# A change to a kernel

A Trainium2 kernel in raw Bass. Each change is traced through the code before it is run; then its result is given, and at the end why.

## The inputs

From the reference program:

~~~python
D_MODEL = 1024
BATCH = 1
SEQ = 512
DEPTH = 1
N_META = 16
BLOCK = 128
PAD = BLOCK - N_META
HEAD_DIM = 64
N_HEADS_A = 8
N_KV_A = 2
GROUP_A = N_HEADS_A // N_KV_A
WINDOW = 128
N_HEADS_B = 8
T5_BUCKETS = 32
T5_MAX_DIST = 128
PEER_HEADS = 8
PEER_NKEYS = 128
PEER_EXPERTS = PEER_NKEYS * PEER_NKEYS
PEER_DQ = 256
PEER_TOPK = 16
PEER_CHUNK = 128
LN_EPS = 1e-5
NEG = -1e30
DEEPNORM_ALPHA = (2 * DEPTH) ** 0.25
DEEPNORM_BETA = (8 * DEPTH) ** -0.25
FORGET_BIAS = 3.0
W_QA = N_HEADS_A * HEAD_DIM
W_KA = N_KV_A * HEAD_DIM
W_B = N_HEADS_B * HEAD_DIM
IN_SIZES = (W_QA, W_KA, W_KA, W_B, W_B, W_B, N_HEADS_B, D_MODEL, D_MODEL)
IN_VALUE_COLS = (False, False, True, False, False, True, False, False, False)
IN_COLS = W_QA + 2 * W_KA + 3 * W_B + N_HEADS_B + 2 * D_MODEL
kernel_name = 'hybrid_swa_fox_peer_block'
_drawn_inputs = setup_inputs
def setup_inputs(seed: int = 0) -> dict:
    key = jax.random.key(seed)
    ks = jax.random.split(key, 24)
    f32 = jnp.float32
    D = D_MODEL
    beta = DEEPNORM_BETA
    nrm = lambda k, shape, s: jax.random.normal(k, shape, f32) * s
    x = nrm(ks[0], (BATCH, SEQ, D), 1.0)
    meta_tokens = nrm(ks[1], (N_META, D), 1.0)
    emb_ln_g = 1.0 + nrm(ks[2], (D,), 0.02)
    emb_ln_b = nrm(ks[3], (D,), 0.02)
    rel_bias = nrm(ks[4], (T5_BUCKETS, N_HEADS_A), 0.5)
    in_keys = jax.random.split(ks[5], len(IN_SIZES))
    w_in = jnp.concatenate(
        [nrm(kk, (DEPTH, D, n), D ** -0.5 * (beta if isv else 1.0))
         for kk, n, isv in zip(in_keys, IN_SIZES, IN_VALUE_COLS)], axis=-1)
    b_in = nrm(ks[6], (DEPTH, IN_COLS), 0.02)
    f0 = W_QA + 2 * W_KA + 3 * W_B
    b_in = b_in.at[:, f0:f0 + N_HEADS_B].add(FORGET_BIAS)
    attn_sinks = nrm(ks[7], (DEPTH, N_HEADS_A), 0.5)
    w_pa = nrm(ks[8], (DEPTH, W_QA, D), W_QA ** -0.5 * beta)
    w_pb = nrm(ks[9], (DEPTH, W_B, D), W_B ** -0.5 * beta)
    w_o = nrm(ks[10], (DEPTH, D, D), D ** -0.5 * beta)
    ln1_g = 1.0 + nrm(ks[11], (DEPTH, D), 0.02)
    ln1_b = nrm(ks[12], (DEPTH, D), 0.02)
    peer_wq = nrm(ks[13], (DEPTH, D, PEER_HEADS * PEER_DQ), D ** -0.5)
    peer_subkeys = nrm(ks[14], (DEPTH, PEER_HEADS, 2, PEER_NKEYS, PEER_DQ // 2), (PEER_DQ // 2) ** -0.5)
    peer_u = nrm(ks[15], (DEPTH, PEER_EXPERTS, D), D ** -0.5 * beta)
    peer_v = nrm(ks[16], (DEPTH, PEER_EXPERTS, D), beta)
    ln2_g = 1.0 + nrm(ks[17], (DEPTH, D), 0.02)
    ln2_b = nrm(ks[18], (DEPTH, D), 0.02)
    return {'x': x, 'meta_tokens': meta_tokens, 'emb_ln_g': emb_ln_g, 'emb_ln_b': emb_ln_b,
            'rel_bias': rel_bias, 'w_in': w_in, 'b_in': b_in, 'attn_sinks': attn_sinks,
            'w_pa': w_pa, 'w_pb': w_pb, 'w_o': w_o, 'ln1_g': ln1_g, 'ln1_b': ln1_b,
            'peer_wq': peer_wq, 'peer_subkeys': peer_subkeys, 'peer_u': peer_u, 'peer_v': peer_v,
            'ln2_g': ln2_g, 'ln2_b': ln2_b}
def setup_inputs(seed=0):
    import zlib
    import numpy as np
    out = dict(_drawn_inputs(seed))
    spreads = {}
    factors = {'meta_tokens': 21.143,
     'rel_bias': 3.852,
     'attn_sinks': 64.0,
     'ln2_g': 8.243,
     'ln2_b': 8.334}
    for name, (base, spread) in spreads.items():
        noise = np.random.default_rng([zlib.crc32(name.encode()), seed]).standard_normal(out[name].shape)
        drawn = base * np.exp(spread * noise) if base else spread * noise
        out[name] = __import__('jax').numpy.asarray(drawn.astype(out[name].dtype))
    for name, factor in factors.items():
        out[name] = (out[name] * factor).astype(out[name].dtype)
    return out
~~~

## The kernel

This version passes the check below. Parts that the changes do not touch are left out, as marked.

~~~python
from contextlib import ExitStack
import numpy as np
import concourse.bass as bass
from concourse import mybir
P = 128
D = 1024
SEQ = 512
META = 16
COLS = SEQ + META
HALF = COLS // 2
KT = D // P
NBLK = SEQ // P
HEADS = 8
HD = 64
NKEYS = 128
TOPK = 16
BUCKETS = 32
EPS = 1e-5
ALPHA = 2.0 ** 0.25
NEG = -1e30
LOWEST = -3.0e38
GATE_SCALE = 2.0 ** 15
RING = 4
N_PROJ = 19
N_MERGE = 24
N_OUT = 8
N_PQ = 16
FIRST_MERGE = N_PROJ
N_GATE = 2 * (KT - 1)
UNIT_TILES = 2
FIRST_MIX = FIRST_MERGE + N_GATE
FIRST_OUT = FIRST_MERGE + N_MERGE
FIRST_PQ = FIRST_OUT + N_OUT
FIRST_U = FIRST_PQ + N_PQ
FIRST_V = FIRST_U + NKEYS
UNITS = 2 * NBLK * HEADS
GROUP = 4
NGROUP = NKEYS // GROUP
BGROUP = NGROUP // NBLK
CHUNK = P // (BGROUP // 2 * GROUP)
RANGES = BGROUP // 2 * 2
BRANGE = NKEYS // RANGES
TOP_MARKS = 46
HOT_MARKS = 12
BATCHES = SEQ // CHUNK
F32 = mybir.dt.float32
F32R = mybir.dt.float32r
F16 = mybir.dt.float16
U32 = mybir.dt.uint32
ALU = mybir.AluOpType
ACT = mybir.ActivationFunctionType
AX = mybir.AxisListType
C_ID, C_MASK, C_IOTA, C_IOTA16, C_EPS, C_ONE = 0, 128, 256, 384, 400, 401
C_COLS = 402
class Chain:
    def __init__(self, eng, sem):
        self.eng, self.sem, self.n, self.past = eng, sem, 0, 0
    def mark(self, ins):
        ins.then_inc(self.sem, 1)
        self.n += 1
    def settle(self):
        self.eng.wait_ge(self.sem, self.n + self.past)
    def settle_apart(self, memset, spare):
        self.settle()
        memset(spare, 0.0)
    def link(self, ins):
        self.mark(ins)
        self.settle()
    def loop(self, i, each):
        self.start, self.each, self.past = self.n, each, i * each
    def end(self, times):
        assert self.n - self.start == self.each, (self.n - self.start, self.each)
        self.n = self.start + self.each * times
        self.past = 0
def unit_of(u):
    window = u < UNITS // 2
    n, h = (u % (UNITS // 2)) // HEADS, u % HEADS
    tile, half = (h % 4, h // 4) if window else (h // 2, h % 2)
    return window, n, h, tile, half
def pieces_of(u):
    window, n, _, _, _ = unit_of(u)
    if window:
        return [(0, META, None), (META, P, 0)] if n == 0 else [(0, P, n - 1), (P, P, n)]
    return [(0, META, None)] + [(META + P * b, P, b) for b in range(n + 1)]
def width_of(u):
    c, k, _ = pieces_of(u)[-1]
    return c + k
PAIRED = UNITS // 2
STEPS = [(u, u + 1) for u in range(0, PAIRED, 2)] + [(u,) for u in range(PAIRED, UNITS)]
N_STEPS = len(STEPS)
def placed(s):
    return [(u, i * width_of(u)) for i, u in enumerate(STEPS[s])]
def pieces_at(s):
    return [(u, first + c, keys, b) for u, first in placed(s) for c, keys, b in pieces_of(u)]
def has_meta(s):
    return sum(b is None for _, _, _, b in pieces_at(s))
def tiles_before(s):
    return min(KT * N_GATE, UNIT_TILES * sum(len(x) for x in STEPS[:s]))
def slab_ended(s):
    done, before = tiles_before(s + 1) // KT, tiles_before(s) // KT
    return done - 1 if 0 <= s < N_STEPS and done > before else None
def block_ended(s):
    return STEPS[s][-1] // HEADS if 0 <= s < N_STEPS and STEPS[s][-1] % HEADS == HEADS - 1 else None
def build(nc, x, meta, consts, buckets, outside, norm_cols, b_cols, rel_bias, sinks, w_proj, w_merge, w_out,
          w_pq, subkeys, u_exp, v_exp, norm_rows, out):
    ctx = ExitStack()
    with ctx:
        def sem(name):
            return ctx.enter_context(nc.semaphore(name))
        def place(stack, **specs):
            return [stack.enter_context(nc.sbuf_tensor(n, s, t)) for n, (s, t) in specs.items()]
# ... lines 112 to 124 left out
            late_gates, = place(s, late_gates=([P, N_GATE // 2, SEQ], F32))
        acc, = place(ctx, acc=([P, KT, SEQ], F32))
        with ExitStack() as s:
            xin, xT = place(s, xin=([P, 5, D], F32), xT=([P, 2, COLS], F32))
            stats, mv, rs = place(s, stats=([P, 5, 12], F32), mv=([P, 5, 2], F32), rs=([P, 4, 5], F32))
        with ExitStack() as s:
            vT, logf = place(s, vT=([P, 5, COLS], F32), logf=([HEADS, 6, COLS], F32))
        with ExitStack() as s:
            oT_hi, oT_lo = place(s, oT_hi=([P, 2, 4, SEQ], F32R), oT_lo=([P, 2, 4, SEQ], F32R))
            with ExitStack() as t:
                kaT, qbT, kbT = place(t, kaT=([P, COLS], F32), qbT=([P, 4, SEQ], F32), kbT=([P, 4, COLS], F32))
                vN, vM = place(t, vN=([P, NBLK, 640], F32), vM=([META, 640], F32))
                ckB, cq = place(t, ckB=([P, HEADS, COLS], F32), cq=([P, NBLK, HEADS], F32))
                pexp, pT, pM = place(t, pexp=([P, 2, COLS], F32), pT=([P, 2, SEQ], F32), pM=([META, 2, 2, P], F32))
                nmax, rsum, sexp, snk = place(t, nmax=([P, UNITS], F32), rsum=([P, 2, UNITS], F32),
                                              sexp=([P, UNITS], F32), snk=([P, 2, HEADS], F32))
                with ExitStack() as v:
                    relb, buck, wrow = place(v, relb=([BUCKETS, HEADS], F32), buck=([BUCKETS, 3 * P], F32),
                                             wrow=([HEADS, 2, 3 * P], F32))
                early_gates, = place(t, early_gates=([P, N_GATE // 2, SEQ], F32))
            gate, mix = place(s, gate=([P, 2, 2, SEQ], F32), mix=([P, 2, 2, SEQ], F32))
            m_hi, m_lo = place(s, m_hi=([P, KT, SEQ], F32R), m_lo=([P, KT, SEQ], F32R))
            r_hi, r_lo = place(s, r_hi=([P, 2, SEQ], F32R), r_lo=([P, 2, SEQ], F32R))
        with ExitStack() as s:
            sq_hi, sq_lo, sq, rinv, nw = place(s, sq_hi=([P, 2, SEQ], F32R), sq_lo=([P, 2, SEQ], F32R),
                                               sq=([P, 2, SEQ], F32), rinv=([P, SEQ], F32), nw=([P, 2, SEQ], F32))
        with ExitStack() as s:
            now, keys, best = place(s, now=([P, 2, 2, NKEYS], F32), keys=([P, 2, P], F32), best=([P, P], F32))
            rest, cand, topv, topi, topf = place(
                s, rest=([P, 2 * NKEYS], F32), cand=([P, TOPK * TOPK], F32),
                topv=([P, 2, TOPK], F32), topi=([P, 2, TOPK], U32), topf=([P, 2, TOPK], F32))
            flat, pos, posf, eq = place(s, flat=([P, TOPK], U32), pos=([P, 2, TOPK], U32),
                                        posf=([P, 2, TOPK], F32), eq=([P, 2, TOPK, TOPK], F32))
            gsum, iaT, ibT, gT_hi, gT_lo, iota_h = place(
                s, gsum=([P, 3, HEADS], F32), iaT=([P, P], F16), ibT=([P, P], F16), gT_hi=([P, P], F16),
                gT_lo=([P, P], F16), iota_h=([P, NKEYS, CHUNK], F16))
            hotA, hotB, hotG_hi, hotG_lo = place(
                s, hotA=([P, 2, NKEYS, CHUNK], F16), hotB=([P, NKEYS, CHUNK], F16),
                hotG_hi=([P, 2, NKEYS, CHUNK], F16), hotG_lo=([P, 2, NKEYS, CHUNK], F16))
            gelu, = place(s, gelu=([P, RING, SEQ], F32))
            with ExitStack() as t:
                sk_raw, sk_hi, sk_lo = place(t, sk_raw=([P, 2 * HEADS, NKEYS], F32),
                                             sk_hi=([P, 2 * HEADS, NKEYS], F32R), sk_lo=([P, 2 * HEADS, NKEYS], F32R))
                pq_hi, pq_lo, sc = place(t, pq_hi=([P, 2, SEQ], F32R), pq_lo=([P, 2, SEQ], F32R), sc=([P, 2, SEQ], F32))
            with ExitStack() as t:
                gates, gate_first = place(t, gates=([P, NKEYS, P], F32), gate_first=([P, RING, (NBLK - 1) * P], F32))
            tok, gain_shift = place(s, tok=([P, NBLK, D], F32), gain_shift=([P, 2, D], F32))
            stats2, mv2, rs2 = place(s, stats2=([P, NBLK, 12], F32), mv2=([P, NBLK, 2], F32), rs2=([P, 5, NBLK], F32))
            half_pad, = place(s, half_pad=([P, (NKEYS // 2) * P - (NBLK + 2) * D - NBLK * (12 + 2 + 5)], F32))
            hi_x, lo_x = place(s, hi_x=([P, RING, D], F32R), lo_x=([P, RING, D], F32R))
        with ExitStack() as s:
            gel_in, gate_in, act_t = place(s, gel_in=([P, RING, SEQ], F32), gate_in=([P, RING, SEQ], F32),
                                           act_t=([P, RING, SEQ], F32))
        psS = ctx.enter_context(nc.psum_tensor("psS", [P, 2, 2 * SEQ], F32))
        psT = ctx.enter_context(nc.psum_tensor("psT", [P, 2 * SEQ], F32))
        psO = ctx.enter_context(nc.psum_tensor("psO", [P, 2, SEQ], F32))
        banks = [psS[:, 0, 0:SEQ], psS[:, 0, SEQ:], psS[:, 1, 0:SEQ], psS[:, 1, SEQ:],
                 psT[:, 0:SEQ], psT[:, SEQ:], psO[:, 0, :], psO[:, 1, :]]
        wide = [psS[:, 0, :], psS[:, 1, :], psT[:, :], psO[:, :, :].rearrange("p o q -> p (o q)")]
        w_dram = nc.dram_tensor("w_dram", [P, HEADS, 3 * P], F32).ap()
        c_dram = nc.dram_tensor("c_dram", [HEADS, COLS], F32).ap()
        sc_dram = nc.dram_tensor("sc_dram", [NBLK, P, 2 * HEADS * NKEYS], F32).ap()
        gelu_dram = nc.dram_tensor("gelu_dram", [NKEYS, P, SEQ], F32).ap()
        gates_dram = nc.dram_tensor("gates_dram", [NKEYS, P, SEQ], F32).ap()
        cst_in, bias_in, x_in, keys_in = sem("cst_in"), sem("bias_in"), [sem(f"x_in{t}") for t in range(5)], sem("keys_in")
        landed = [sem(f"landed{r}") for r in range(RING)]
        hi_done, lo_done, slab_used = sem("hi_done"), sem("lo_done"), sem("slab_used")
        std_done, norm_done, turned, xT_done, hT_hi_done, hT_lo_done = (
            sem("std_done"), sem("norm_done"), sem("turned"), sem("xT_done"), sem("hT_hi_done"), sem("hT_lo_done"))
        evacuated = sem("evacuated")
        z_done, soft_done, c_done, c_out, ck_in, c_turned = (
            sem("z_done"), sem("soft_done"), sem("c_done"), sem("c_out"), sem("ck_in"), sem("c_turned"))
# ... lines 197 to 210 left out
        gelu_done, top_done = sem("gelu_done"), sem("top_done")
# ... lines 212 to 215 left out
        last_out = [sem(f"last_out{r}") for r in range(2)]
        hot_done, G_mm, G_act, gates_out = sem("hot_done"), sem("G_mm"), sem("G_act"), sem("gates_out")
        gel_in_s, gate_in_s = [sem(f"gel_in{r}") for r in range(RING)], [sem(f"gate_in{r}") for r in range(RING)]
        vhi_done, vlo_done, act_done, ahi_done, alo_done = (
# ... lines 220 to 223 left out
        act_step, dve_step = sem("act_step"), sem("dve_step")
        block = ctx.enter_context(nc.Block())
        def slab_source(n):
            if n < FIRST_MERGE:
                return w_proj[n]
            if n < FIRST_OUT:
                return w_merge[n - FIRST_MERGE]
            if n < FIRST_PQ:
                return w_out[n - FIRST_OUT]
            if n < FIRST_U:
                return w_pq[n - FIRST_PQ]
            return u_exp[n - FIRST_U]
        def landed_wait(eng, n, i=0, per=0):
            eng.wait_ge(landed[n % RING], 16 * (n // RING + 1) + i * (16 * per // RING))
        def load(sp, n, source, i=0, per=0):
            if n >= RING:
                sp.wait_ge(lo_done, n - RING + 1 + i * per)
            sp.dma_start(raw[:, n % RING, :], source).then_inc(landed[n % RING], 16)
        def split_hi(act, n, i=0, per=0, done=hi_done):
            landed_wait(act, n, i, per)
            if n >= RING:
                act.wait_ge(slab_used, n - RING + 1 + i * per)
            nc.scalar.activation(hi[:, n % RING, :], raw[:, n % RING, :], ACT.Copy).then_inc(done, 1)
        def split_lo(dve, n, i=0, per=0):
            dve.wait_ge(hi_done, n + 1 + i * per)
            nc.vector.tensor_tensor(lo[:, n % RING, :], raw[:, n % RING, :], hi[:, n % RING, :].bitcast(F32),
                                    ALU.subtract).then_inc(lo_done, 1)
        def output_parts(slot):
            if slot < RING:
                return hi[:, (FIRST_V + slot) % RING, :], lo[:, (FIRST_V + slot) % RING, :]
            return hi_x[:, slot - RING, :], lo_x[:, slot - RING, :]
        def split_product(out_ap, w_h, w_l, x_h, x_l, start, stop):
            nc.tensor.matmul(out_ap, w_h, x_l, start=start, stop=False)
            nc.tensor.matmul(out_ap, w_l, x_h, start=False, stop=False)
            return nc.tensor.matmul(out_ap, w_h, x_h, start=False, stop=stop)
        def slab_parts(slot, k):
            return hi[:, slot, k * P:(k + 1) * P], lo[:, slot, k * P:(k + 1) * P]
        def store_gates(eng, t, first, sem_out):
            bs = bass.ds(first, BRANGE)
            eng.dma_start(gates_dram[bs, :, t * P:(t + 1) * P].rearrange("b a c -> a b c"),
                          gates[:, bs, :]).then_inc(sem_out, 16)
        def gate_input(v):
            half = N_GATE // 2
            return early_gates[:, v, :] if v < half else late_gates[:, v - half, :]
        AHEAD = 3
        def wait_at(eng, semaphore, first, per, i):
            if not isinstance(i, int) or first + per * i > 0:
                eng.wait_ge(semaphore, first + per * i)
        def exp_count(s):
            return sum(2 if unit_of(u)[0] else 1 for step in STEPS[:s + 1] for u in step)
        def meta_count(s):
            return sum(has_meta(t) > 0 for t in range(s + 1))
        @block.sync
        def _(sp):
# ... lines 278 to 305 left out
            for j in range(GROUP):
                sp.wait_ge(gelu_done, NKEYS - GROUP + j + 1)
                sp.dma_start(gelu_dram[NKEYS - GROUP + j], gelu[:, j, :]).then_inc(gelu_out[j], 16)
            sp.wait_ge(G_act, BATCHES)
            def load_tiles(b, j, i, cols=SEQ):
                sp.wait_ge(act_done, j - RING + 1 + RING * i)
                sp.dma_start(gel_in[:, j, :], gelu_dram[b]).then_inc(gel_in_s[j], 16)
                sp.dma_start(gate_in[:, j, 0:cols], gates_dram[b][:, 0:cols]).then_inc(gate_in_s[j], 16)
            def load_group(i, cols=SEQ):
                for j in range(GROUP):
                    sp.wait_ge(vlo_done, i * GROUP + (j - RING + 1))
                    sp.dma_start(raw[:, (FIRST_V + j) % RING, :],
                                 v_exp[i * GROUP + j]).then_inc(landed[(FIRST_V + j) % RING], 16)
                    load_tiles(i * GROUP + j, j, i, cols)
# ... lines 320 to 331 left out
        def _(pool):
            pool.wait_ge(w_done, 1)
            pool.dma_start(w_dram.rearrange("q h m -> h q m"),
                           wrow[:, 0, :].unsqueeze(1).to_broadcast([HEADS, P, 3 * P])).then_inc(w_stored, 16)
            pool.wait_ge(w_stored, 16)
            skewed = bass.AP(w_dram.tensor, P - 1, [[3 * P * HEADS - 1, P], [3 * P, HEADS], [1, 2 * P]])
# ... lines 338 to 347 left out
            for k in range(KT):
                pool.wait_ge(hT_lo_done, KT + k + 1)
                nc.gpsimd.tensor_scalar(acc[:, k, :], acc[:, k, :], ALPHA, None, ALU.mult).then_inc(scaled, 1)
            for q in range(N_PQ):
                pool.wait_ge(sc_done, q + 1)
# ... lines 353 to 356 left out
            def load_now(t, h, r):
                pool.dma_start(now[:, r, :, :].rearrange("p s k -> p (s k)"),
                               sc_dram[t][:, bass.ds(h * 2 * NKEYS, 2 * NKEYS)]).then_inc(now_in[r], 16)
# ... lines 360 to 373 left out
        def _(act):
# ... lines 375 to 387 left out
            for n in range(N_PROJ):
                split_hi(act, n + AHEAD)
                if n == 1:
                    act.wait_ge(z_done, 1)
                    own.link(nc.scalar.activation(logf[:, 1, :], logf[:, 0, :], ACT.Abs))
                    own.link(nc.scalar.activation(logf[:, 2, :], logf[:, 1, :], ACT.Exp, scale=-1.0))
                    nc.scalar.activation(logf[:, 3, :], logf[:, 2, :], ACT.Ln, bias=one[0:HEADS, :]).then_inc(soft_done, 1)
# ... lines 395 to 492 left out
            def split_first_hi(v):
                split_hi(act, FIRST_V + v, done=vhi_done)
            def expert_step(j, i, block=None, before_gelu=None, stored=None):
# ... lines 496 to 508 left out
                if block is not None:
                    first = block * BGROUP + BGROUP // 2
                    act.wait_ge(G_mm, (i - first) * GROUP + (block * (P // CHUNK) + j + 1))
                    src = (psT[:, :], psO[:, :, :].rearrange("p o q -> p (o q)"))[j % 2]
                    nc.scalar.activation(gates[:, :, bass.ds((i - first) * (GROUP * CHUNK) + j * CHUNK, CHUNK)],
                                         src.rearrange("p (c b) -> p b c", c=CHUNK), ACT.Copy,
                                         scale=1.0 / GATE_SCALE).then_inc(G_act, 1)
            def gate_exp(t):
                act.wait_ge(less_done, t + 1)
                nc.scalar.activation(best[:, :], best[:, :], ACT.Exp).then_inc(g_exp_done, 1)
# ... lines 519 to 521 left out
            for t in range(NBLK):
# ... lines 523 to 532 left out
                act.wait_ge(idx_turned, t + 1)
                nc.scalar.activation(gT_hi[:, :], banks[5][:, 0:P], ACT.Copy, scale=GATE_SCALE).then_inc(gT_hi_done, 1)
                for r in range(2):
                    act.wait_ge(sc_out[r], 16 * N_PQ // 2)
# ... lines 537 to 541 left out
                if t == NBLK - 1:
                    for j in range(GROUP):
                        expert_step(j, end - 1, t)
                act.wait_ge(G_act, (t + 1) * (P // CHUNK))
            def weigh(j, g, par):
                slot = par * GROUP + j
                if not (isinstance(g, int) and g == 0):
                    act.wait_ge(landed[(FIRST_V + j) % RING], 16 * ((FIRST_V + j) // RING + 1) + g * 16)
                    wait_at(act, v_mm, -KT, KT, g)
                    nc.scalar.activation(output_parts(slot)[0], raw[:, (FIRST_V + j) % RING, :], ACT.Copy).then_inc(vhi_done, 1)
                act.wait_ge(act_done, g * GROUP + (j + 1))
                nc.scalar.activation(hT_hi[:, slot, 0:SEQ], act_t[:, j, :], ACT.Copy).then_inc(ahi_done, 1)
# ... lines 554 to 572 left out
        def _(dve):
            own = Chain(dve, dve_step)
            V = nc.vector
            def newton(y, var, t1):
                own.link(V.tensor_tensor(t1, y, y, ALU.mult))
                own.link(V.scalar_tensor_tensor(t1, var, EPS, t1, ALU.add, ALU.mult))
                own.link(V.tensor_scalar(t1, t1, -0.5, 1.5, ALU.mult, ALU.add))
                own.link(V.tensor_tensor(y, y, t1, ALU.mult))
            own.link(V.memset(mv[:, :, :], 1.0))
            for t in range(NBLK + 1):
                rows = P if t < NBLK else META
# ... lines 584 to 588 left out
            own.settle()
            own.link(V.tensor_copy(rs[:, 1, :], mv[:, :, 1]))
            dve.wait_ge(cst_in, 48)
            V.tensor_copy(rs[:, 2, :], mv[:, :, 0]).then_inc(norm_done, 1)
            dve.wait_ge(std_done, 1)
            own.link(V.reciprocal(rs[:, 3, :], rs[:, 0, :]))
            newton(rs[:, 3, :], rs[:, 1, :], rs[:, 2, :])
            for t in range(NBLK + 1):
                rows = P if t < NBLK else META
                V.tensor_scalar(xin[0:rows, t, :], xin[0:rows, t, :], mv[0:rows, t, 0:1], rs[0:rows, 3, t:t + 1],
                                ALU.subtract, ALU.mult).then_inc(norm_done, 1)
            for k in range(KT):
                dve.wait_ge(xT_done, k + 1)
# ... lines 602 to 604 left out
                if k < AHEAD:
                    split_lo(dve, k)
            V.tensor_scalar(mean_of[:, :], ident, 0.0, 1.0 / D, ALU.mult, ALU.add).then_inc(mean_set, 1)
            dve.wait_ge(bias_in, 64)
            dve.wait_ge(w_mm, 1)
            V.tensor_tensor(wrow[:, 0, :], psO[0:HEADS, 0, 0:3 * P], wrow[:, 1, :], ALU.add).then_inc(w_done, 1)
            own.link(V.tensor_scalar(snk[:, 1, :], snk[:, 0, :], -1.0, None, ALU.mult))
            for n in range(N_PROJ):
                split_lo(dve, n + AHEAD)
                dve.wait_ge(slab_used, n + 1)
                bias = bcol[:, n:n + 1]
                def halves(v):
                    return v.rearrange("p (b c) -> p b c", b=2)
# ... lines 618 to 623 left out
                if 1 <= n <= 4 or 7 <= n <= 10:
                    dst = (qaT[:, n - 1, :] if n <= 4 else qbT[:, n - 7, :])
                    V.tensor_scalar(dst, psS[:, n % 2, 0:SEQ], bias, HD ** -0.5, ALU.add, ALU.mult).then_inc(evacuated, 1)
                else:
                    dst = kaT[:, :] if n == 5 else vT[:, 0, :] if n == 6 else (
                        kbT[:, n - 11, :] if n <= 14 else vT[:, n - 14, :])
                    if n == 5 or 11 <= n <= 14:
                        V.tensor_scalar(dst[:, 0:META], ps[:, 1, HALF - META:], bias, None, ALU.add)
                        V.tensor_scalar(dst[:, META:META + HALF], ps[:, 0, :], bias, None, ALU.add)
                        V.tensor_scalar(dst[:, META + HALF:], ps[:, 1, 0:HALF - META], bias, None,
                                        ALU.add).then_inc(evacuated, 1)
                    else:
                        V.tensor_scalar(halves(dst), ps, bias, None, ALU.add).then_inc(evacuated, 1)
                if n == 3:
                    dve.wait_ge(soft_done, 1)
                    own.mark(V.memset(logf[:, 1, :], 1.0))
                    own.link(V.tensor_tensor(logf[:, 4, :], logf[:, 4, :], logf[:, 3, :], ALU.subtract))
                    own.link(V.tensor_tensor_scan(logf[:, 5, SEQ:COLS], logf[:, 1, SEQ:COLS], logf[:, 4, SEQ:COLS],
                                                  0.0, ALU.mult, ALU.add))
                    V.tensor_tensor_scan(logf[:, 5, 0:SEQ], logf[:, 1, 0:SEQ], logf[:, 4, 0:SEQ],
                                         logf[:, 5, COLS - 1:COLS], ALU.mult, ALU.add).then_inc(c_done, 1)
                if n == 8:
                    dve.wait_ge(c_turned, 1)
                    own.link(V.tensor_copy(cq[:, :, :].rearrange("p n h -> p (n h)"), psO[:, 1, 0:NBLK * HEADS]))
            dve.wait_ge(biasA_in, 16)
            dve.wait_ge(ck_in, 16)
            for s in range(N_STEPS + 4):
# ... lines 651 to 653 left out
                def sum_done():
                    if last_step:
                        dve.wait_ge(exp_done, exp_count(s - 1))
                        if unit_of(u0)[0]:
                            r0 = rsum[:, 0, u0:u1]
                            own.mark(V.tensor_tensor(r0, r0, sexp[:, u0:u1], ALU.add))
                def invert_sum():
                    if last_step:
                        own.mark(V.reciprocal(rsum[:, 1, u0:u1], rsum[:, 0, u0:u1]))
                if s < N_STEPS:
                    u, count = STEPS[s][0], len(STEPS[s])
                    window, n, h, tile, half = unit_of(u)
                    L = width_of(u)
                    S = psS[:, s % 2, 0:count * L].rearrange("p (g k) -> p g k", g=count)
                    dve.wait_ge(s_mm, s + 1)
                    if window:
                        own.mark(V.tensor_tensor(S, S, biasA[:, h:h + count, 2 * P - L:2 * P], ALU.add))
                        sum_done()
                        own.settle()
                        own.mark(V.tensor_reduce(nmax[:, u:u + count], S, AX.X, ALU.max, negate=True))
                        invert_sum()
                        own.settle()
                        V.tensor_tensor(nmax[:, u:u + count], nmax[:, u:u + count], snk[:, 1, h:h + count],
                                        ALU.min).then_inc(nmax_done, 1)
                    else:
# ... lines 679 to 683 left out
                        own.mark(V.tensor_tensor(S[:, :, L - P:L], S[:, :, L - P:L],
                                                 mask.unsqueeze(1).to_broadcast([P, count, P]), ALU.add))
                        invert_sum()
                        own.settle()
                        V.tensor_reduce(nmax[:, u:u + count], S, AX.X, ALU.max, negate=True).then_inc(nmax_done, 1)
                else:
                    sum_done()
# ... lines 691 to 693 left out
                if last_step:
                    for v, first in placed(s - 1):
                        probs = pexp[:, (s - 1) % 2, first:first + width_of(v)]
                        ins = V.tensor_scalar(probs, probs, rsum[:, 1, v:v + 1], None, ALU.mult)
                    ins.then_inc(p_done, 1)
                v = slab_ended(s)
# ... lines 700 to 707 left out
            for m in range(KT):
# ... lines 709 to 715 left out
                for j in range(2):
                    own.mark(V.tensor_tensor(mix[:, m % 2, j, :], banks[4 + 2 * (m % 2) + j], gate[:, m % 2, j, :], ALU.mult))
                own.settle()
                V.tensor_tensor(mix[:, m % 2, 0, :], mix[:, m % 2, 0, :], mix[:, m % 2, 1, :], ALU.add).then_inc(mix_done, 1)
# ... lines 720 to 722 left out
            for m in range(KT):
                split_lo(dve, FIRST_OUT + m + AHEAD)
                own.link(V.tensor_tensor(acc[:, m, :], hT_hi[:, m, 0:SEQ].bitcast(F32), hT_lo[:, m, 0:SEQ].bitcast(F32),
                                         ALU.add))
                dve.wait_ge(slab_used, FIRST_OUT + m + 1)
                V.scalar_tensor_tensor(acc[:, m, :], acc[:, m, :], ALPHA, psS[:, m % 2, 0:SEQ],
                                       ALU.mult, ALU.add).then_inc(r_done, 1)
                dve.wait_ge(r_hi_done, m + 1)
                if m >= 2:
# ... lines 732 to 744 left out
            dve.wait_ge(sd_done, 1)
            own.link(V.reciprocal(rinv[:, :], nw[:, 0, :]))
            newton(rinv[:, :], banks[5], nw[:, 1, :])
            for k in range(KT + 1):
                if k < KT:
                    V.scalar_tensor_tensor(acc[:, k, :], acc[:, k, :], ncol[:, 2 * KT + k:2 * KT + k + 1], rinv[:, :],
                                           ALU.mult, ALU.mult).then_inc(gained, 1)
                if k >= 1:
                    dve.wait_ge(hT_hi_done, KT + k)
# ... lines 754 to 764 left out
            def top_half(part, r, unit, loads):
                cols = bass.ds(unit * TOPK, TOPK)
                if part == 0:
# ... lines 768 to 773 left out
                        own.mark(V.max_index(topi[:, p, 0:8], topv[:, p, 0:8], now[:, r, p, :]))
                        own.mark(V.match_replace(rest[:, p * NKEYS:(p + 1) * NKEYS], topv[:, p, 0:8], now[:, r, p, :], LOWEST))
                    own.settle_apart(V.memset, spare[:, :])
                    for p in range(2):
                        own.mark(V.max(topv[:, p, 8:16], rest[:, p * NKEYS:(p + 1) * NKEYS]))
                    own.settle_apart(V.memset, spare[:, :])
                    for p in range(2):
                        own.mark(V.max_index(topi[:, p, 8:16], topv[:, p, 8:16], rest[:, p * NKEYS:(p + 1) * NKEYS]))
                    own.link(V.tensor_tensor(cand[:, :].rearrange("p (a b) -> p a b", a=TOPK),
                                             topv[:, 0, :].unsqueeze(2).to_broadcast([P, TOPK, TOPK]),
                                             topv[:, 1, :].unsqueeze(1).to_broadcast([P, TOPK, TOPK]), ALU.add))
                    own.mark(V.tensor_copy(topf[:, :, :], topi[:, :, :]))
                    own.mark(V.max(topv[:, 0, 0:8], cand[:, :]))
                if part == 1:
                    own.settle_apart(V.memset, spare[:, :])
                    own.mark(V.max_index(flat[:, 0:8], topv[:, 0, 0:8], cand[:, :]))
                    own.mark(V.match_replace(rest[:, :], topv[:, 0, 0:8], cand[:, :], LOWEST))
                    own.settle_apart(V.memset, spare[:, :])
                    own.mark(V.max(topv[:, 0, 8:16], rest[:, :]))
                    own.settle_apart(V.memset, spare[:, :])
                    own.mark(V.max_index(flat[:, 8:16], topv[:, 0, 8:16], rest[:, :]))
                    own.link(V.tensor_copy(best[:, cols], topv[:, 0, :]))
                    own.mark(V.tensor_single_scalar(pos[:, 0, :], flat[:, :], 4, ALU.logical_shift_right))
                    own.link(V.tensor_single_scalar(pos[:, 1, :], flat[:, :], TOPK - 1, ALU.bitwise_and))
                    own.link(V.tensor_copy(posf[:, :, :], pos[:, :, :]))
                    whole = [P, 2, TOPK, TOPK]
                    own.link(V.tensor_tensor(eq[:, :, :, :], posf[:, :, :].unsqueeze(3).to_broadcast(whole),
                                             iota16.unsqueeze(1).unsqueeze(1).to_broadcast(whole), ALU.is_equal))
                    own.link(V.tensor_tensor(eq[:, :, :, :], eq[:, :, :, :], topf[:, :, :].unsqueeze(2).to_broadcast(whole),
                                             ALU.mult))
                    V.tensor_reduce(keys[:, :, cols], eq[:, :, :, :], AX.X, ALU.add).then_inc(top_done, 1)
            def hot(q, toks, r):
                wait_at(dve, G_mm, -1, 1, q)
                def spread(v):
                    return v[:, toks].unsqueeze(1).to_broadcast([P, NKEYS, CHUNK])
                own.mark(V.tensor_tensor(hotA[:, r], spread(iaT), iota_h[:, :, :], ALU.is_equal))
                own.link(V.tensor_tensor(hotB[:, :, :], spread(ibT), iota_h[:, :, :], ALU.is_equal))
                own.mark(V.tensor_tensor(hotG_hi[:, r], hotB[:, :, :], spread(gT_hi), ALU.mult))
                V.tensor_tensor(hotG_lo[:, r], hotB[:, :, :], spread(gT_lo), ALU.mult).then_inc(hot_done, 1)
                dve.wait_ge(hot_done, q + 1)
            def split_first_lo(v):
                wh, wl = output_parts(v)
                dve.wait_ge(vhi_done, v + 1)
                V.tensor_tensor(wl, raw[:, (FIRST_V + v) % RING, :], wh.bitcast(F32), ALU.subtract).then_inc(vlo_done, 1)
            def top_group(i, t):
                for j in range(GROUP):
                    split_lo(dve, FIRST_U + j + AHEAD, i, GROUP)
                    k = i - t * BGROUP
                    top_half(j % 2, j // 2, k * 2 + j // 2, k + (t * HEADS // 2 + 1))
            def hot_group(i, t):
                k = i - (t * BGROUP + BGROUP // 2)
                for j in range(GROUP):
                    if isinstance(i, int) and GROUP * i + j + AHEAD >= NKEYS:
                        split_first_lo(GROUP * i + j + AHEAD - NKEYS)
                    else:
                        split_lo(dve, FIRST_U + j + AHEAD, i, GROUP)
                    hot(k * GROUP + (t * (P // CHUNK) + j), bass.ds(k * (GROUP * CHUNK) + j * CHUNK, CHUNK), j % 2)
            for c in range(CHUNK):
                own.mark(V.tensor_copy(iota_h[:, :, c], cst[:, C_IOTA:C_IOTA + P]))
            own.settle()
            for t in range(NBLK):
                start, mid, end = BGROUP * t, BGROUP * t + BGROUP // 2, BGROUP * (t + 1)
                if t == 0:
                    top_group(0, 0)
                    start = 1
                with dve.Fori(start, mid) as i:
                    own.loop(i - start, TOP_MARKS)
                    top_group(i, t)
                    own.end(mid - start)
                dve.wait_ge(top_done, HEADS * (t + 1))
                b3 = best[:, :].rearrange("p (u k) -> p u k", k=TOPK)
                own.link(V.tensor_reduce(gsum[:, 2, :], b3, AX.X, ALU.max))
                V.tensor_tensor(b3, b3, gsum[:, 2, :].unsqueeze(2).to_broadcast([P, HEADS, TOPK]),
                                ALU.subtract).then_inc(less_done, 1)
                dve.wait_ge(g_exp_done, t + 1)
                own.link(V.tensor_reduce(gsum[:, 0, :], b3, AX.X, ALU.add))
                own.link(V.reciprocal(gsum[:, 1, :], gsum[:, 0, :]))
                V.tensor_tensor(b3, b3, gsum[:, 1, :].unsqueeze(2).to_broadcast([P, HEADS, TOPK]),
                                ALU.mult).then_inc(g_done, 1)
                dve.wait_ge(idx_turned, t + 1)
                own.mark(V.tensor_copy(iaT[:, :], banks[4][:, 0:P]))
                own.mark(V.tensor_copy(ibT[:, :], banks[4][:, P:2 * P]))
                dve.wait_ge(gT_hi_done, t + 1)
                own.link(V.scalar_tensor_tensor(gT_lo[:, :], banks[5][:, 0:P], GATE_SCALE, gT_hi[:, :],
                                                ALU.mult, ALU.subtract))
                if t == NBLK - 1:
                    end -= 1
                if t == 0:
                    hot_group(mid, 0)
                    mid += 1
                with dve.Fori(mid, end) as i:
# ... lines 865 to 868 left out
            def weigh(j, g, par, part):
                slot = par * GROUP + j
                wh, wl = output_parts(slot)
                if part == 0:
# ... lines 873 to 877 left out
                    if isinstance(g, int) and g < 2:
                        cut = (NBLK - 1) * P
                        own.mark(V.tensor_tensor(act_t[:, j, cut:], gel_in[:, j, cut:], gates[:, g * GROUP + j, :], ALU.mult))
                        own.settle()
                    tile = gate_first if isinstance(g, int) and g == 0 else gate_in
                    V.tensor_tensor(act_t[:, j, 0:cut], gel_in[:, j, 0:cut], tile[:, j, 0:cut], ALU.mult).then_inc(act_done, 1)
                    if not (isinstance(g, int) and g == 0 and j < AHEAD):
                        dve.wait_ge(vhi_done, g * GROUP + (j + 1))
                        V.tensor_tensor(wl, raw[:, (FIRST_V + j) % RING, :], wh.bitcast(F32), ALU.subtract).then_inc(vlo_done, 1)
                else:
                    dve.wait_ge(ahi_done, g * GROUP + (j + 1))
                    V.tensor_tensor(hT_lo[:, slot, 0:SEQ], act_t[:, j, :], hT_hi[:, slot, 0:SEQ].bitcast(F32),
                                    ALU.subtract).then_inc(alo_done, 1)
            def group(g, par, last=False):
                for m in range(KT):
                    first = isinstance(g, int) and g == 0
                    parts = [m] if not first else [] if m < KT // 2 else [2 * m - KT, 2 * m - KT + 1]
                    for part in parts if not last else []:
                        weigh(part // 2, g + 1, 1 - par, part % 2)
                    dve.wait_ge(v_mm, g * KT + (m + 1))
                    V.tensor_tensor(acc[:, m, :], acc[:, m, :], banks[4 + m % 4], ALU.add).then_inc(y_added, 1)
            dve.wait_ge(G_act, BATCHES)
            dve.wait_ge(scaled, KT)
            for j in range(GROUP):
# ... lines 902 to 909 left out
            group(NGROUP - 2, 0)
            group(NGROUP - 1, 1, last=True)
            for t in range(NBLK):
                dve.wait_ge(out_turned, t + 1)
# ... lines 914 to 920 left out
            dve.wait_ge(std2_done, 1)
            own.link(V.reciprocal(rs2[:, 3, :], rs2[:, 0, :]))
            newton(rs2[:, 3, :], rs2[:, 1, :], rs2[:, 2, :])
            V.scalar_tensor_tensor(rs2[:, 4, :], mv2[:, :, 0], -1.0, rs2[:, 3, :], ALU.mult, ALU.mult).then_inc(rs2_done, 1)
            dve.wait_ge(rows_in, 16)
            for t in range(NBLK):
                dve.wait_ge(unit_done, t + 1)
                own.link(V.tensor_tensor(tok[:, t, :], tok[:, t, :], gain_shift[:, 0, :], ALU.mult))
                V.tensor_tensor(tok[:, t, :], tok[:, t, :], gain_shift[:, 1, :], ALU.add).then_inc(tok_done, 1)
        @block.tensor
        def _(pe):
            mm, turn = nc.tensor.matmul, nc.tensor.transpose
            def slab(n, slot, out_ap, x_h, x_l, ks, ends=(True, True)):
                for a, (k, kx) in enumerate(ks):
                    wh, wl = slab_parts(slot, k)
                    last = split_product(out_ap, wh, wl, x_h(kx), x_l(kx), ends[0] and a == 0,
                                         ends[1] and a == len(ks) - 1)
                return last
            def tokens(k):
                return hT_hi[:, k, 0:SEQ]
            def tokens_lo(k):
                return hT_lo[:, k, 0:SEQ]
# ... lines 943 to 952 left out
            pe.wait_ge(bias_in, 64)
            mm(psO[0:HEADS, 0, 0:3 * P], relb[:, :], buck[:, :], start=True, stop=True).then_inc(w_mm, 1)
            pe.wait_ge(xT_done, KT)
            for n in range(N_PROJ):
# ... lines 957 to 990 left out
            def key_runs(u):
                runs = []
                for c, width, b in pieces_of(u):
                    k = 0 if b is None else META + b * P
                    if runs and runs[-1][2] == k:
                        runs[-1] = (*runs[-1][:2], k + width)
                    else:
                        runs.append((c, k, k + width))
                c, k0, k1 = runs[-1]
                if c + k1 - k0 > SEQ:
                    runs[-1:] = [(c, k0, k0 + SEQ - c), (SEQ, k0 + SEQ - c, k1)]
                return runs
            for s in range(-1, N_STEPS + 2):
                r = s + 1
                if r < N_STEPS:
                    if r >= 2:
                        pe.wait_ge(exp_done, exp_count(r - 2))
                    for u, first in placed(r):
# ... lines 1009 to 1013 left out
                        for c, k0, k1 in key_runs(u):
                            k = kaT[rows, k0:k1] if window else kbT[rows, tile, k0:k1]
                            last = mm(psS[:, r % 2, first + c:first + c + k1 - k0], q, k, start=True, stop=True)
                    last.then_inc(s_mm, 1)
                for done in range(tiles_before(max(s, 0)), tiles_before(s + 1)):
# ... lines 1019 to 1042 left out
                if s >= 2:
# ... lines 1044 to 1046 left out
                    for u in STEPS[s - 2]:
# ... lines 1048 to 1052 left out
                        f = half * HD if window else P + h * HD
                        dst = psO[HD * half:HD * half + HD, w % 2, tile * P:(tile + 1) * P]
                        pieces = pieces_of(u)
                        for a, (_, _, b) in enumerate(pieces):
                            ends = dict(start=a == 0, stop=a == len(pieces) - 1)
                            if b is None:
                                last = mm(dst, vM[:, f:f + HD], pM[:, s % 2, at_meta, :], **ends)
                                at_meta += 1
                            else:
                                last = mm(dst, vN[:, b, f:f + HD], pT[:, s % 2, at:at + P], **ends)
                                at += P
                    last.then_inc(pv_mm, 1)
# ... lines 1065 to 1079 left out
            def feature_mean(k):
                pe.wait_ge(r_lo_done, k + 1)
                mm(banks[4], mean_of[:, :], r_lo[:, k % 2, :], start=k == 0, stop=False)
                mm(banks[4], mean_of[:, :], r_hi[:, k % 2, :], start=False, stop=k == KT - 1).then_inc(mean_mm, 1)
            pe.wait_ge(gate_done, 2 * KT)
            for m in range(N_OUT):
# ... lines 1086 to 1094 left out
            feature_mean(KT - 1)
            for k in range(KT):
                pe.wait_ge(sq_lo_done, k + 1)
                mm(banks[5], mean_of[:, :], sq_lo[:, k % 2, :], start=k == 0, stop=False)
                mm(banks[5], mean_of[:, :], sq_hi[:, k % 2, :], start=False, stop=k == KT - 1).then_inc(var_mm, 1)
            for q in range(N_PQ + 1):
                if q < N_PQ:
                    n = FIRST_PQ + q
                    pe.wait_ge(lo_done, n + 1)
                    if q >= 2:
                        pe.wait_ge(pq_lo_done, q - 1)
                    if q == 0:
                        for k in range(KT):
                            pe.wait_ge(hT_lo_done, KT + k + 1)
                            last = slab(n, n % RING, psS[:, 0, 0:SEQ], tokens, tokens_lo, [(k, k)], ends=(k == 0, k == KT - 1))
                        last.then_inc(slab_used, 1)
                    else:
                        slab(n, n % RING, psS[:, q % 2, 0:SEQ], tokens, tokens_lo, all_k).then_inc(slab_used, 1)
                if q >= 1:
                    c = q - 1
                    pe.wait_ge(sk_done, 1)
                    pe.wait_ge(pq_lo_done, c + 1)
                    if c >= 4:
                        pe.wait_ge(sc_done, c - 3)
                    for t in range(NBLK):
                        toks = slice(t * P, (t + 1) * P)
                        last = split_product(banks[4 + c % 4][:, toks], pq_hi[:, c % 2, toks], pq_lo[:, c % 2, toks],
                                             sk_hi[:, c, :], sk_lo[:, c, :], True, True)
                    last.then_inc(sc_mm, 1)
            def expert_slab(n, i):
                pe.wait_ge(lo_done, FIRST_U + n + 1 + i * GROUP)
                wait_at(pe, gelu_done, n - GROUP + 1, GROUP, i)
                slab(FIRST_U + n, (FIRST_U + n) % RING, banks[n % GROUP], tokens, tokens_lo, all_k).then_inc(slab_used, 1)
            def gate_matrices(q, r):
                pe.wait_ge(hot_done, q + 1)
                wait_at(pe, G_act, -1, 1, q)
                for c in range(CHUNK):
                    dst = banks[4 + 2 * r + c // 4][:, (c % 4) * P:(c % 4 + 1) * P]
                    mm(dst, hotA[:, r, :, c], hotG_hi[:, r, :, c], start=True, stop=False)
                    last = mm(dst, hotA[:, r, :, c], hotG_lo[:, r, :, c], start=False, stop=True)
                last.then_inc(G_mm, 1)
            def expert_group(i, t=None):
                for j in range(GROUP):
                    if not (isinstance(i, int) and GROUP * i + j + 1 >= NKEYS):
                        expert_slab(j + 1, i)
                    if t is not None:
                        k = i - (t * BGROUP + BGROUP // 2)
                        gate_matrices(k * GROUP + (t * (P // CHUNK) + j), j % 2)
            pe.wait_ge(pq_lo_done, N_PQ)
            pe.wait_ge(sc_done, N_PQ)
            expert_slab(0, 0)
            for t in range(NBLK):
                start, mid, end = BGROUP * t, BGROUP * t + BGROUP // 2, BGROUP * (t + 1)
                if t == 0:
                    expert_group(0)
                    start = 1
                with pe.Fori(start, mid) as i:
                    expert_group(i)
                pe.wait_ge(g_done, t + 1)
                if t > 0:
                    pe.wait_ge(G_act, t * (P // CHUNK))
                turn(banks[4][:, 0:P], keys[:, 0, :], ident)
                turn(banks[4][:, P:2 * P], keys[:, 1, :], ident)
                last = turn(banks[5][:, 0:P], best[:, :], ident)
                last.then_inc(idx_turned, 1)
                if t == 0:
                    expert_group(mid, 0)
                    mid += 1
                if t == NBLK - 1:
                    end -= 1
                with pe.Fori(mid, end) as i:
                    expert_group(i, t)
            expert_group(NGROUP - 1, NBLK - 1)
            def group(g, par):
                pe.wait_ge(vlo_done, (g + 1) * GROUP)
                pe.wait_ge(alo_done, (g + 1) * GROUP)
                for m in range(KT):
                    wait_at(pe, y_added, m - 3, KT, g)
                    for j in range(GROUP):
                        slot = par * GROUP + j
                        wh, wl = output_parts(slot)
                        cols = slice(m * P, (m + 1) * P)
                        last = split_product(banks[4 + m % 4], wh[:, cols], wl[:, cols],
                                             hT_hi[:, slot, 0:SEQ], hT_lo[:, slot, 0:SEQ], j == 0, j == GROUP - 1)
                    last.then_inc(v_mm, 1)
            pe.wait_ge(G_act, BATCHES)
            for g in range(2):
                group(g, g)
# ... lines 1183 to 1207 left out
def tiles(w):
    k, f = w.shape
    return w.reshape(k // P, P, f // P, P).transpose(2, 1, 0, 3)
def kernel(x, meta_tokens, emb_ln_g, emb_ln_b, rel_bias, w_in, b_in, attn_sinks, w_pa, w_pb, w_o,
# ... lines 1212 to 1245 left out
    }
    nc = bacc.Bacc("TRN2", target_bir_lowering=False, num_devices=1)
    arrays, args = {}, []
    for name, v in ins.items():
        v = np.ascontiguousarray(v)
        arrays[f"in_{name}"] = v
        args.append(nc.dram_tensor(f"in_{name}", v.shape, mybir.dt.from_np(v.dtype), kind="ExternalInput").ap())
    out = nc.dram_tensor("out_0", (SEQ, D), F32, kind="ExternalOutput").ap()
# ... lines 1254 to 1257 left out
~~~

## The check

Each version is built for the chip and then run in the instruction-level simulator with its race detector on. The run must end, and the outputs must be finite and agree with the reference within bounds. A version can fail by a data race, a semaphore race, a deadlock, NaN or inf, wrong values, a read of memory that it has not written, or a refusal by the build. The simulator fills memory that was never written with NaN and refuses most reads of bytes that still belong to an earlier tile.

## Change 1, to the kernel above

~~~diff
--- before.py
+++ after.py
@@ -155,12 +155,13 @@
                 topv=([P, 2, TOPK], F32), topi=([P, 2, TOPK], U32), topf=([P, 2, TOPK], F32))
             flat, pos, posf, eq = place(s, flat=([P, TOPK], U32), pos=([P, 2, TOPK], U32),
                                         posf=([P, 2, TOPK], F32), eq=([P, 2, TOPK, TOPK], F32))
-            gsum, iaT, ibT, gT_hi, gT_lo, iota_h = place(
+            gsum, iaT, ibT, gT_hi, gT_lo, iota_h, _ = place(
                 s, gsum=([P, 3, HEADS], F32), iaT=([P, P], F16), ibT=([P, P], F16), gT_hi=([P, P], F16),
-                gT_lo=([P, P], F16), iota_h=([P, NKEYS, CHUNK], F16))
+                gT_lo=([P, P], F16), iota_h=([P, NKEYS, 2], F16),
+                iota_pad=([P, NKEYS, CHUNK - 2], F16))
             hotA, hotB, hotG_hi, hotG_lo = place(
-                s, hotA=([P, 2, NKEYS, CHUNK], F16), hotB=([P, NKEYS, CHUNK], F16),
-                hotG_hi=([P, 2, NKEYS, CHUNK], F16), hotG_lo=([P, 2, NKEYS, CHUNK], F16))
+                s, hotA=([P, 2, CHUNK // 2, NKEYS, 2], F16), hotB=([P, CHUNK // 2, NKEYS, 2], F16),
+                hotG_hi=([P, 2, CHUNK // 2, NKEYS, 2], F16), hotG_lo=([P, 2, CHUNK // 2, NKEYS, 2], F16))
             gelu, = place(s, gelu=([P, RING, SEQ], F32))
             with ExitStack() as t:
                 sk_raw, sk_hi, sk_lo = place(t, sk_raw=([P, 2 * HEADS, NKEYS], F32),
@@ -804,12 +805,14 @@
                     V.tensor_reduce(keys[:, :, cols], eq[:, :, :, :], AX.X, ALU.add).then_inc(top_done, 1)
             def hot(q, toks, r):
                 wait_at(dve, G_mm, -1, 1, q)
+                whole = [P, CHUNK // 2, NKEYS, 2]
                 def spread(v):
-                    return v[:, toks].unsqueeze(1).to_broadcast([P, NKEYS, CHUNK])
-                own.mark(V.tensor_tensor(hotA[:, r], spread(iaT), iota_h[:, :, :], ALU.is_equal))
-                own.link(V.tensor_tensor(hotB[:, :, :], spread(ibT), iota_h[:, :, :], ALU.is_equal))
-                own.mark(V.tensor_tensor(hotG_hi[:, r], hotB[:, :, :], spread(gT_hi), ALU.mult))
-                V.tensor_tensor(hotG_lo[:, r], hotB[:, :, :], spread(gT_lo), ALU.mult).then_inc(hot_done, 1)
+                    return v[:, toks].rearrange("p (q c) -> p q c", c=2).unsqueeze(2).to_broadcast(whole)
+                key = iota_h[:, :, :].unsqueeze(1).to_broadcast(whole)
+                own.mark(V.tensor_tensor(hotA[:, r], spread(iaT), key, ALU.is_equal))
+                own.link(V.tensor_tensor(hotB[:, :, :, :], spread(ibT), key, ALU.is_equal))
+                own.mark(V.tensor_tensor(hotG_hi[:, r], hotB[:, :, :, :], spread(gT_hi), ALU.mult))
+                V.tensor_tensor(hotG_lo[:, r], hotB[:, :, :, :], spread(gT_lo), ALU.mult).then_inc(hot_done, 1)
                 dve.wait_ge(hot_done, q + 1)
             def split_first_lo(v):
                 wh, wl = output_parts(v)
@@ -828,7 +831,7 @@
                     else:
                         split_lo(dve, FIRST_U + j + AHEAD, i, GROUP)
                     hot(k * GROUP + (t * (P // CHUNK) + j), bass.ds(k * (GROUP * CHUNK) + j * CHUNK, CHUNK), j % 2)
-            for c in range(CHUNK):
+            for c in range(2):
                 own.mark(V.tensor_copy(iota_h[:, :, c], cst[:, C_IOTA:C_IOTA + P]))
             own.settle()
             for t in range(NBLK):
@@ -1125,13 +1128,14 @@
                 pe.wait_ge(lo_done, FIRST_U + n + 1 + i * GROUP)
                 wait_at(pe, gelu_done, n - GROUP + 1, GROUP, i)
                 slab(FIRST_U + n, (FIRST_U + n) % RING, banks[n % GROUP], tokens, tokens_lo, all_k).then_inc(slab_used, 1)
-            def gate_matrices(q, r):
-                pe.wait_ge(hot_done, q + 1)
-                wait_at(pe, G_act, -1, 1, q)
+            def gate_matrices(n, r):
+                pe.wait_ge(hot_done, n + 1)
+                wait_at(pe, G_act, -1, 1, n)
                 for c in range(CHUNK):
                     dst = banks[4 + 2 * r + c // 4][:, (c % 4) * P:(c % 4 + 1) * P]
-                    mm(dst, hotA[:, r, :, c], hotG_hi[:, r, :, c], start=True, stop=False)
-                    last = mm(dst, hotA[:, r, :, c], hotG_lo[:, r, :, c], start=False, stop=True)
+                    q, s = c // 2, c % 2
+                    mm(dst, hotA[:, r, q, :, s], hotG_hi[:, r, q, :, s], start=True, stop=False)
+                    last = mm(dst, hotA[:, r, q, :, s], hotG_lo[:, r, q, :, s], start=False, stop=True)
                 last.then_inc(G_mm, 1)
             def expert_group(i, t=None):
                 for j in range(GROUP):
~~~

### Trace

1. The hunks, in order.
   - Allocation: `iota_h` shrinks from `[P, NKEYS, CHUNK]` to `[P, NKEYS, 2]`. A new unnamed tensor `iota_pad` of `[P, NKEYS, CHUNK - 2]` follows it, bound to `_`.
   - Allocation: `hotA`, `hotG_hi` and `hotG_lo` become `[P, 2, CHUNK // 2, NKEYS, 2]`, and `hotB` becomes `[P, CHUNK // 2, NKEYS, 2]`.
   - `hot`: the four vector operations use 4-dim views; marks and semaphores keep their places.
   - The `iota_h` fill runs over two columns instead of CHUNK.
   - `gate_matrices`: the parameter is renamed `n`, and the matmul operands are indexed by `q, s = c // 2, c % 2`.

2. Constants. NGROUP = 128 // 4 = 32, BGROUP = 32 // 4 = 8 and CHUNK = 128 // (4 * 4) = 8. So CHUNK // 2 = 4, CHUNK - 2 = 6, and P // CHUNK is 16 batches per token block. BATCHES = 64.

3. Space. The old `iota_h` takes 128 * 8 * 2 = 2048 bytes per partition. The new one takes 512 and `iota_pad` takes 1536, 2048 together. `hotA` is 2 * 4 * 128 * 2 = 2048 elements against 2 * 128 * 8 = 2048; the other three likewise keep their sizes. All sizes are multiples of 32 bytes, so the tensors behind keep their positions, including the overlays sized through `half_pad`. Unpacking gives seven targets for seven specs, in keyword order as `place` iterates `specs.items()`. The name `_` is later only a function name. `iota_pad` is never read, so its unwritten bytes cannot surface.

4. Is all of `iota_h` written before it is read? `for c in range(2)` writes `iota_h[:, :, 0]` and `iota_h[:, :, 1]` from `cst[:, C_IOTA:C_IOTA + P]`, each 128 elements at a 2-element step. Together they cover all 256 elements. Both are marked, and `own.settle()` waits for both before the block loop. The key view reads only those 256 elements, repeated by a zero step over the 4 pairs. No unwritten byte is read.

5. Do the counts still fit? `own.n` after the fill is six lower than before. Chain waits use the same running `n`, and `loop` takes `self.start` from it, so the shift is uniform. In `hot` the marks are `hotA`, `hotB` and `hotG_hi`, which is 3; over GROUP = 4 calls that is 12 = HOT_MARKS. The last operation still increments `hot_done`. The count agrees.

6. Are the view shapes consistent? In the first call, `hot_group(mid, 0)` with mid = 4, k = 0 and j = 0, so `toks` = ds(0, 8). `v[:, toks]` is [128, 8]; the rearrange with c=2 gives [128, 4, 2]; `unsqueeze(2)` gives [128, 4, 1, 2]; the broadcast gives [128, 4, 128, 2]. The key goes [128, 128, 2] to [128, 1, 128, 2] to the same shape. `hotA[:, r]` is [128, 4, 128, 2], and `hotB` matches.
   In a loop trip `toks` starts at k * 32 + j * 8 with a register k, and the static count 8 still splits into 4 by 2. The last start for a block is 3 * 32 + 3 * 8 = 120, ending at 128, inside `iaT`.

7. Does the vector instruction take that many dimensions? `spread` has free dims [2, 4], [0, 128], [1, 2], which do not merge: three free dims. The Trainium skill, under DVE scalar operands and state, names the tensor-tensor layout as three 3-D patterns. The unchanged `topf[:, :, :].unsqueeze(2).to_broadcast(whole)` in `top_half` already needs steps 16, 0 and 1 over three unmergeable free dims in a `tensor_tensor`, so this rank is exercised by a printed line. The key merges to two dims and the output to one. Each operand's partitions come from dim 0 with 128 channels starting at partition 0, so no two SBUF inputs start in different quadrants.
   The register offset was already on this operand. Whether splitting a register-sliced view is accepted by the builder is not shown on any printed line with a split, though `store_gates` permutes a register-sliced view; the split touches only the static count and steps.

8. Do values land under the right token? `hotA[p, r, q, key, s]` compares `iaT[p, start + 2q + s]` with key. `gate_matrices` takes `hotA[:, r, c // 2, :, c % 2]`, which is token start + c. For c = 0 that is (0, 0), for c = 5 it is (2, 1), and for c = 7 it is (3, 1). `hotG_hi` and `hotG_lo` use the same indices, so the contraction over the 128 (unit, rank) partitions matches the earlier one. The destination is `banks[4 + 2 * r + c // 4]` at column (c % 4) * 128. With r = 0 it lies in banks 4 and 5, with r = 1 in 6 and 7. The scalar engine reads it as `"p (c b) -> p b c"`, unchanged in layout. Token numbering agrees.

9. Did the rename in `gate_matrices` disturb the waits? Before the loop come `pe.wait_ge(hot_done, n + 1)` and `wait_at(pe, G_act, -1, 1, n)`, both on the parameter. The local `q` is assigned only inside the `c` loop, after them, so the pair index never reaches a wait. `s` is also local to the function; it does not rebind the attention loop's `s`. The caller passes positionally. In `hot`, the string `"p (q c)"` does not touch the parameter `q`, so `wait_ge(hot_done, q + 1)` still uses the batch. The name `whole` is local to `hot`.

10. Are buffer reuses still ordered? At batch 2, r = 0, `wait_at(dve, G_mm, -1, 1, 2)` waits for G_mm >= 1, the completion of batch 0's matmuls, which read `hotA[:, 0]` and both `hotG` halves at slot 0. The new layout keeps r outside the other dims, so slot 0 and slot 1 are disjoint 1024-element halves. Batch 3 waits for G_mm >= 2, covering batch 1. `hotB` is read by both products of batch q, and the closing `dve.wait_ge(hot_done, q + 1)` covers the second. The first product, `hotG_hi`, carries only a mark, settled by the next call's `own.link` on `hotB`. That link waits only after the overwrite of `hotB`, so does the first product race it? Vector instructions on that engine's strict FIFO are followed by the wait on the later `hotG_lo`, so the earlier one has completed in queue order. Reader and writer are the same bytes, engine and program order as the passing kernel, and the new layout changes no address range of `hotB`. `hotB` is settled by `own.link` before the products read it.

11. Matmul operands. The stationary and moving operands are fp16 at a step of 2 elements, 128 columns each, in SBUF, with even byte starts. Before, the step was 8. The Trainium skill's alignment rule of a multiple of the element size holds for the odd `s` start, 2 bytes in. Accumulation flags are unchanged: start then stop for each 128-column region, with each group closed before the next opens in that bank.

12. Left-out lines (constants, part of `expert_step`, `kernel`, parts of `top_half` and `weigh`) are not needed for the changed buffers as far as printed; their contents are not assumed.

13. Weighing. No certain or schedule-dependent fault emerged. The riskiest new access is the three-free-dim register-offset `spread` operand, whose rank is supported by the `topf` broadcast in `top_half`; the token mapping is closed by `q, s = c // 2, c % 2`. The small remaining risk is a builder refusal of that view. The forecast is that the version passes.

Verdict before the run: it passes the check (chance of passing: 92 in 100).

### Result

The version passed the check. It also gave the right result on a Trainium2 chip.

## Why change 1 passed

A near version failed with a data race:

~~~text
RaceCondition: Single-core race (core 0)
WRITE(act_t) without proper synchronization with prior op READ(gelu) that updates gelu_out0 to 512, but this WRITE only waited on gelu_out0 >= 496. The prior op is SDMA packets on HWDGE queue of SP (qSPDynamicHW) engines 0,1,2,3,4,5,6,7,8,9,10,11,12,13,14,15 (#343 on engine 0).
Prior Instruction I-300 :  SP DMACopy wait:S[gelu_done]>=125 out=[dt.float32@gelu_dram_set+8126464:[[512, 128], [1, 512]]] in=[dt.float32@gelu_set:[[2048, 128], [1, 512]]] queue=qSPDynamicHW mode=Copy oob_is_err=True cce_op=AluOpType.bypass single_packet=False ant_dge_precooked=True  update:S[gelu_out0]+=16
[cut]
~~~

From that version to this one:

~~~diff
--- before.py
+++ after.py
@@ -156,7 +156,8 @@
             flat, pos, posf, eq = place(s, flat=([P, TOPK], U32), pos=([P, 2, TOPK], U32),
                                         posf=([P, 2, TOPK], F32), eq=([P, 2, TOPK, TOPK], F32))
-            gsum, iaT, ibT, gT_hi, gT_lo, iota_h = place(
+            gsum, iaT, ibT, gT_hi, gT_lo, iota_h, _ = place(
                 s, gsum=([P, 3, HEADS], F32), iaT=([P, P], F16), ibT=([P, P], F16), gT_hi=([P, P], F16),
-                gT_lo=([P, P], F16), iota_h=([P, NKEYS, 2], F16))
+                gT_lo=([P, P], F16), iota_h=([P, NKEYS, 2], F16),
+                iota_pad=([P, NKEYS, CHUNK - 2], F16))
             hotA, hotB, hotG_hi, hotG_lo = place(
                 s, hotA=([P, 2, CHUNK // 2, NKEYS, 2], F16), hotB=([P, CHUNK // 2, NKEYS, 2], F16),
~~~

The easiest place to break is address overlap, not the one-hot arithmetic. `gel_in, gate_in, act_t` sit in a later scope than `gelu`, so their addresses likely overlay the earlier scope's. By the printed shapes, from the common base, `act_t` spans bytes 16384 to 24576 per partition. `gelu` starts at 25888 while `iota_h` plus `iota_pad` take 2048 bytes, leaving 1312 bytes clear.

`iota_pad=([P, NKEYS, CHUNK - 2], F16)` supplies 1536 of those 2048 bytes. Without it `gelu` starts at 24352, and the last 224 bytes of `act_t`, in ring slot 3, fall on `gelu` slot 0.

The near version's message shows this: WRITE(act_t) against READ(gelu) by I-300. That is the tail store `gelu_dram[NKEYS - GROUP + j]` with j = 0: it waits for gelu_done 125, and its offset 8126464 is tile 124. It brings gelu_out0 to 512; the write had waited only for 496. The differing lines add no wait. They move the memory apart, so none is needed.

The deciding rule comes from the message: a compute engine's write over bytes a DMA still reads must be ordered after that DMA has finished, as a wait for its full count does. The Trainium skill agrees that only the full increment proves a DMA finished. The layout change itself is sound because `q, s = c // 2, c % 2` matches the new views.

The trace in hindsight. The forecast was right. Step 3 decided it: 512 plus 1536 bytes equals the old 2048, so tensors behind keep their positions. It mentions overlays but never checks `act_t` against `gelu`, and step 13 names the `spread` operand as the riskiest access instead, though the near run shows the pad was what mattered. No step that bears on the result is false; step 3's remark that `_` is later only a function name overlooks the loop target in `for a, (_, _, b) in enumerate(pieces):`, which is local to its function and harmless. The result settles step 7's open doubt: the builder accepts the split of the register-sliced view, and the chip gave the right values. Step 12 leaves the unprinted lines alone, and the wait on gelu_out0 at 496 is among them.

To carry over. When a change shrinks a buffer in a scope that later scopes overlay, recompute in bytes where every tensor placed after it lands against the later scope's tensors, and check that in any new overlap each access is ordered after every earlier conflicting access to those bytes, the last DMA on them included; a never-read pad may be what keeps them apart.
